# A change to a kernel

A Trainium2 kernel in Tile for eight cores. Each change is traced through the code before it is run; then its result is given, and at the end why.

## The inputs

From the reference program:

~~~python
D_MODEL = 2048
BATCH = 1
SEQ = 256
DEPTH = 1
GRID_W = 64
CTX_LEN = 256
D_MIX = D_MODEL
HEAD_DIM = 128
D_ATTN = D_MIX // 2
N_Q_HEADS = D_ATTN // HEAD_DIM
N_KV_HEADS = 2
Q_PER_KV = N_Q_HEADS // N_KV_HEADS
D_KV = N_KV_HEADS * HEAD_DIM
WINDOW = 128
BLOCK = 128
D_GMLP = D_MIX // 4
N_GMLP_HEADS = D_GMLP // HEAD_DIM
GMLP_CHUNK = 128
D_CONV = D_MIX - D_ATTN - D_GMLP
CONV_WIDTH = 31
Q_END = D_ATTN
K_END = Q_END + D_KV
V_END = K_END + D_KV
G_END = V_END + 2 * D_GMLP
D_IN = G_END + 2 * D_CONV
N_EXPERTS = 16
N_EXPERT_GROUPS = 4
EXPERTS_PER_GROUP = N_EXPERTS // N_EXPERT_GROUPS
TOP_K = 2
D_EXPERT = 1024
ROPE_THETA = 10000.0
EPS = 1e-6
NEG_INF = -1e30
kernel_name = 'hybrid_parallel_heads_dit_block'
_drawn_inputs = setup_float32
def setup_float32(seed: int = 0) -> dict:
    key = jax.random.key(0)
    ks = jax.random.split(key, 26)
    f32 = jnp.float32
    D = D_MODEL
    def nrm(k, shape, s):
        return jax.random.normal(k, shape, f32) * s
    return {
        'x': nrm(ks[0], (BATCH, SEQ, D), 1.0),
        'c': nrm(ks[1], (BATCH, D), 1.0),
        'ctx': nrm(ks[2], (BATCH, CTX_LEN, D), 1.0),
        'c_ctx': nrm(ks[3], (D,), 1.0),
        'w_mod': nrm(ks[4], (DEPTH, D, 6 * D), 0.5 * D ** -0.5),
        'b_mod': nrm(ks[5], (DEPTH, 6 * D), 0.02),
        'norm_mix_g': 1.0 + nrm(ks[6], (DEPTH, D), 0.02),
        'norm_ffn_g': 1.0 + nrm(ks[7], (DEPTH, D), 0.02),
        'w_in': nrm(ks[8], (DEPTH, D, D_IN), D ** -0.5),
        'w_out': nrm(ks[9], (DEPTH, D_MIX, D), D_MIX ** -0.5),
        'q_norm_g': 1.0 + nrm(ks[10], (DEPTH, HEAD_DIM), 0.02),
        'k_norm_g': 1.0 + nrm(ks[11], (DEPTH, HEAD_DIM), 0.02),
        'attn_sink': nrm(ks[12], (DEPTH, N_Q_HEADS), 0.5),
        'gmlp_ln_g': 1.0 + nrm(ks[13], (DEPTH, D_GMLP), 0.02),
        'gmlp_ln_b': nrm(ks[14], (DEPTH, D_GMLP), 0.02),
        'gmlp_w_s': nrm(ks[15], (DEPTH, N_GMLP_HEADS, GMLP_CHUNK, GMLP_CHUNK), GMLP_CHUNK ** -0.5),
        'gmlp_b_s': 1.0 + nrm(ks[16], (DEPTH, N_GMLP_HEADS, GMLP_CHUNK), 0.02),
        'conv_w': nrm(ks[17], (DEPTH, CONV_WIDTH, D_CONV), CONV_WIDTH ** -0.5),
        'conv_b': nrm(ks[18], (DEPTH, D_CONV), 0.02),
        'conv_ln_g': 1.0 + nrm(ks[19], (DEPTH, D_CONV), 0.02),
        'conv_ln_b': nrm(ks[20], (DEPTH, D_CONV), 0.02),
        'w_router': nrm(ks[21], (D, N_EXPERTS), D ** -0.5),
        'router_bias': nrm(ks[22], (N_EXPERTS,), 0.01),
        'w_gate': nrm(ks[23], (DEPTH, N_EXPERTS, D, D_EXPERT), D ** -0.5),
        'w_up': nrm(ks[24], (DEPTH, N_EXPERTS, D, D_EXPERT), D ** -0.5),
        'w_down': nrm(ks[25], (DEPTH, N_EXPERTS, D_EXPERT, D), D_EXPERT ** -0.5),
    }
def setup_float32(seed=0):
    import zlib
    import numpy as np
    out = dict(_drawn_inputs(seed))
    spreads = {}
    factors = {'norm_mix_g': 5.218,
     'q_norm_g': 24.207,
     'k_norm_g': 25.789,
     'attn_sink': 8.0,
     'gmlp_ln_g': 33.024,
     'gmlp_ln_b': 34.322,
     'gmlp_b_s': 32.171,
     'conv_b': 64.0,
     'conv_ln_g': 200.0,
     'conv_ln_b': 64.0,
     'norm_ffn_g': 8.0,
     'router_bias': 7.804}
    for name, (base, spread) in spreads.items():
        noise = np.random.default_rng([zlib.crc32(name.encode()), seed]).standard_normal(out[name].shape)
        drawn = base * np.exp(spread * noise) if base else spread * noise
        out[name] = __import__('jax').numpy.asarray(drawn.astype(out[name].dtype))
    for name, factor in factors.items():
        out[name] = (out[name] * factor).astype(out[name].dtype)
    return out
def setup_inputs():
    return {k: jnp.asarray(v).astype(jnp.bfloat16) for k, v in setup_float32(0).items()}
~~~

## The kernel

This version passes the check below. Parts that the changes do not touch are left out, as marked.

~~~python
from contextlib import ExitStack
import numpy as np
import ml_dtypes
from concourse import mybir
import concourse.bass as bass
BF = mybir.dt.bfloat16
F32 = mybir.dt.float32
ACT = mybir.ActivationFunctionType
ALU = mybir.AluOpType
AX = mybir.AxisListType
C8 = ("core_a", "core_b", "hbm")
GROUPS = [list(range(8))]
KB = 1024
EPS = 1e-6
def input_shard_spec():
    return {
        "w_in": (None, C8, None),
        "w_out": (None, None, C8),
        "w_gate": (None, C8, None, None),
        "w_up": (None, C8, None, None),
        "w_down": (None, C8, None, None),
        "gmlp_w_s": (None, ("core_a", "core_b"), None, None),
# ... lines 23 to 34 left out
def _tables():
# ... lines 36 to 49 left out
    iota = np.tile(i[None, :], (128, 1))
    id64 = np.concatenate([np.eye(64), np.eye(64)], 0)
    b = np.concatenate([np.eye(128), m0, m1, tri, iota, id64], 1).astype(ml_dtypes.bfloat16)
    sel = np.zeros((4, 256), np.float32)
    sel[0, :128] = sel[2, :128] = 1
# ... lines 55 to 62 left out
def kernel(tc, ins, outs):
    nc = tc.nc
    V, S, T, G, SP = nc.vector, nc.scalar, nc.tensor, nc.gpsimd, nc.sync
# ... lines 66 to 74 left out
    with tc.sbuf_pool(name="big", bufs=1) as big, tc.sbuf_pool(name="sm", bufs=1) as sm, \
            tc.psum_pool(name="ps", bufs=1) as pp:
        def at(shape, dt, name, off_kb):
            return big.tile(shape, dt, name=name, offset=int(off_kb * KB), tag=name)
        def st(shape, dt, name, tag=None):
            return sm.tile(shape, dt, name=name, tag=tag or name)
        def P(i, name, dt=F32):
            return pp.tile([128, 512 if dt == F32 else 1024], dt, name=name, tag=f"b{i}")
        def ag(out_t, in_ap, rep, name):
            with tc.collective(replica_groups=GROUPS, shared_outs=[out_t[:]], sems=1) as cc:
                (r,) = cc.sems
                inc = cc.remote_dma_broadcast_einops(out_t[:], in_ap, remote_sem=r, **rep)
                cc.wait_inc(r, inc, acquire=[out_t[:]])
        def dep(a, b):
            tc.add_manual_dep(a.ins, b.ins.name, mybir.DependencyInfo(
                mybir.DependencyClass.Sync, mybir.DependencyReason.DATA))
        AGK = dict(repeat="R p f -> S p R f")
        rowA = at([128, 2, 1280], BF, "rowA", 0)
        rowB = at([128, 2, 2304], BF, "rowB", 5)
        wiv = ins["w_in"][0, :, :].rearrange("(p j) c -> p j c", j=2)
        order = []
        def spq(**kw):
            d = SP.dma_start(**kw)
            if order:
                tc.add_manual_dep(d.ins, order[-1].ins.name, mybir.DependencyInfo(
                    mybir.DependencyClass.NoSync, mybir.DependencyReason.DATA))
            order.append(d)
            return d
        wmv = ins["w_mod"][0, :, :].rearrange("(r p j) (m c) -> p r j m c", r=8, j=2, m=6)
        def load_wm(m, off):
            t = at([128, 8, 2, 256], BF, f"wm{m}", off)
            for j in range(2):
                spq(out=t[:, :, j, :], in_=wmv[:, :, j, m, bass.ds(pid * 256, 256)])
            return t
        wm = {}
        wm[1] = load_wm(1, 14)
        wm[0] = load_wm(0, 22)
        vec = st([24, 256], BF, "vec")
        apid = S.partition_id()
        S.dma_start(out=vec[8:16, :], in_=ins["c"][0, :].rearrange("(r c) -> r c", r=8))
        S.dma_start(out=vec[16:24, :], in_=ins["c_ctx"][:].rearrange("(r c) -> r c", r=8))
        S.dma_start(out=vec[0:6, :], in_=ins["b_mod"][0, :].rearrange("(m c) -> m c", m=6)[:, bass.ds(apid * 256, 256)])
        S.dma_start(out=vec[6:7, :], in_=ins["norm_mix_g"][:, :])
        S.dma_start(out=vec[7:8, :], in_=ins["norm_ffn_g"][:, :])
        cb = st([128, 704], BF, "cb")
        S.dma_start(out=cb[:], in_=cb_d[:, :])
        cf = st([128, 768], F32, "cf")
        identb, mk0, mk1, tri, iota = (cb[:, 128 * i:128 * i + 128] for i in range(5))
        id64 = cb[:, 640:704]
        identf, swapf = cf[:, 0:128], cf[:, 128:256]
        cosT, sinT = cf[:, 256:512], cf[:, 512:768]
        SP.dma_start(out=rowA[:], in_=wiv[:, :, 0:1280])
        xt = at([128, 4, 2048], BF, "xt", 64)
        for tb in range(2):
            SP.dma_start(out=xt[:, tb, :], in_=ins["x"][0, 128 * tb:128 * tb + 128, :])
        cvec = st([37, 128], BF, "cvec")
        for d in range(2):
            sl = slice(64 * d, 64 * d + 64)
            SP.dma_start(out=cvec[0:31, sl], in_=ins["conv_w"][0, :, :])
            SP.dma_start(out=cvec[31:32, sl], in_=ins["conv_b"][:, :])
            SP.dma_start(out=cvec[32:33, sl], in_=ins["conv_ln_g"][:, :])
            SP.dma_start(out=cvec[33:34, sl], in_=ins["conv_ln_b"][:, :])
        SP.dma_start(out=cvec[34:35, :], in_=ins["q_norm_g"][:, :])
        SP.dma_start(out=cvec[35:36, :], in_=ins["k_norm_g"][:, :])
        SP.dma_start(out=cvec[36:37, :], in_=ins["k_norm_g"][:, :])
        gmr = st([128, 4, 128], BF, "gmr")
        rowB_dma = spq(out=rowB[:], in_=wiv[:, :, 1280:3584])
        ctx_dma = [spq(out=xt[:, 2 + tb, :], in_=ins["ctx"][0, 128 * tb:128 * tb + 128, :]) for tb in range(2)]
        spq(out=gmr[:, 2, :], in_=ins["gmlp_w_s"][0, 0, :, :])
        spq(out=cf[:], in_=cf_d[:, :])
        spq(out=gmr[:, 0, 0:64], in_=ins["gmlp_ln_g"][:, :].to_broadcast([128, 64]))
        spq(out=gmr[:, 0, 64:128], in_=ins["gmlp_ln_b"][:, :].to_broadcast([128, 64]))
        spq(out=gmr[:, 1, :], in_=ins["gmlp_b_s"][0, :, :].to_broadcast([128, 128]))
        spq(out=gmr[:, 3, 0:1], in_=ins["attn_sink"][:, :].to_broadcast([128, 1]))
        spq(out=gmr[:, 3, 16:32], in_=ins["router_bias"][:].unsqueeze(0).to_broadcast([128, 16]))
        stA = at([128, 8, 2, 256], BF, "stA", 32)
        stB = at([128, 8, 2, 384], BF, "stB", 40)
        def cpy(eng, stg, dst0, w, src0, per_dest):
            rv = rowA[:] if src0 < 1280 else rowB[:]
            src0 -= 0 if src0 < 1280 else 1280
            cp = eng.copy if eng is S else eng.tensor_copy
            for j in range(2):
                if per_dest:
                    cp(stg[:, :, j, dst0:dst0 + w], rv[:, j, src0:src0 + 8 * w].rearrange("p (s c) -> p s c", c=w))
                else:
                    for g in range(2):
                        cp(stg[:, 4 * g:4 * g + 4, j, dst0:dst0 + w],
                           rv[:, j, src0 + 128 * g:src0 + 128 * g + 128].unsqueeze(1).to_broadcast([128, 4, 128]))
        WA = at([128, 16, 256], BF, "WA", 128)
        WB = at([128, 16, 384], BF, "WB", 136)
        def a2a(dst, src):
            with tc.collective(replica_groups=GROUPS, shared_outs=[dst], sems=1) as cc:
                (r_,) = cc.sems
                inc = cc.remote_dma_broadcast_einops(dst, src, remote_sem=r_, rearrange="R p S c -> S p R c")
                cc.wait_inc(r_, inc, acquire=[dst])
        es = ExitStack()
        es.enter_context(tc.manual_schedule(engines={
            mybir.EngineType.PE, mybir.EngineType.DVE, mybir.EngineType.Activation, mybir.EngineType.Pool}))
        ones = st([128, 128], F32, "ones")
        V.memset(ones[:], 1.0)
        nhalf = st([128, 8], F32, "nhalf")
        G.memset(nhalf[:], -0.5)
        def rsq(a):
            G.tensor_tensor(a, a, nhalf[:, 0:a.shape[1]], ALU.pow)
        onesb = st([128, 128], BF, "onesb")
        V.memset(onesb[:], 1.0)
        pv = P(0, "pv", BF)
        for j in range(2):
            T.transpose(pv[:, 32 * j:32 * j + 24], vec[:, j::2], identb[0:24, 0:24])
        vT = st([128, 2, 24], F32, "vT")
        V.tensor_copy(vT[:], pv[:, 0:64].rearrange("p (j e) -> p j e", j=2)[:, :, 0:24])
        th = st([128, 2, 16], F32, "th")
        act(th[:], vT[:, :, 8:24], ACT.Tanh, scale=0.5)
        sc = st([128, 2, 16], F32, "sc")
        stt(sc[:], th[:], 1.0, vT[:, :, 8:24], ALU.add, ALU.mult)
        cm = st([128, 8, 2, 4], BF, "cm")
        for w in range(2):
            src = sc[:, :, 8 * w:8 * w + 8].rearrange("p j r -> p r j")
            ts(cm[:, :, :, w], src, 0.5, None, ALU.mult)
            stt(cm[:, :, :, 2 + w], src, 0.5, cm[:, :, :, w], ALU.mult, ALU.subtract)
        modf = st([128, 6, 2, 2], F32, "modf")
        def mod_mm(ms, bank):
            pm = P(bank, "pm")
            for m in ms:
                for j in range(2):
                    o = (m * 2 + j) * 4
                    for kt in (*range(0, 16, 2), *range(1, 16, 2)):
                        mm(pm[:, o:o + 4], lhsT=wm[m][:, kt // 2, kt % 2, j::2], rhs=cm[:, kt // 2, kt % 2, :],
                           start=(kt == 0), stop=(kt == 15))
            return pm
        def mod_ev(pm, ms):
            m0, m1 = min(ms), max(ms) + 1
            v = pm[:, 0:48].rearrange("p (m j f) -> p m j f", m=6, j=2)
            lo = st([128, 6, 2, 2], F32, "modlo")
            V.tensor_copy(lo[:, m0:m1], v[:, m0:m1, :, 2:4])
            tt(modf[:, m0:m1], v[:, m0:m1, :, 0:2], lo[:, m0:m1], ALU.add)
            bm = vT[:, :, m0:m1].rearrange("p j m -> p m j").unsqueeze(3).to_broadcast([128, m1 - m0, 2, 2])
            tt(modf[:, m0:m1], modf[:, m0:m1], bm, ALU.add)
        def warm(bank, n, lhs):
            pw = P(bank, "pw")
            for _ in range(n):
                mm(pw[0:lhs.shape[1], :], lhsT=lhs, rhs=cb[:, 128:640], start=True, stop=True)
        pm01 = mod_mm([0, 1], 5)
        mod_ev(pm01, [0, 1])
        e1s = st([128, 2, 4], F32, "e1s")
        gmix = vT[:, :, 6:7].to_broadcast([128, 2, 2])
        stt(e1s[:, :, 0::2], modf[:, 1], 1.0, gmix, ALU.add, ALU.mult)
        e1r = st([128, 8, 8], F32, "e1r")
        V.tensor_copy(e1s[:, :, 1::2], modf[:, 0])
        ag(e1r, e1s[:].rearrange("p a b -> p (a b)"), AGK, "e1")
        ev = e1r[:].rearrange("p r (j f) -> p (r j) f", j=2)
        cpy(V, stA, 0, 128, 0, True)
        cpy(V, stA, 128, 128, 1024, False)
        st_done = V.memset(ones[0:1, 0:1], 1.0)
        dep(rowB_dma, st_done)
        for d_ in ctx_dma:
            tc.add_manual_dep(d_.ins, rowB_dma.ins.name, mybir.DependencyInfo(
                mybir.DependencyClass.NoSync, mybir.DependencyReason.DATA))
        a2a(WA[:].rearrange("p (r j) c -> p r (j c)", j=2), stA[:].rearrange("p s j c -> p s (j c)"))
        xT = at([128, 16, 512], BF, "xT", 80)
        def xq(w, q, bank):
            px = P(bank, "px", BF)
            pv4 = px[:].rearrange("p (k b t) -> p k b t", k=4, b=2)
            for k in range(4):
                kt = 4 * q + k
                for b in range(2):
                    T.transpose(pv4[:, k, b, :], xt[:, 2 * w + b, 256 * (kt // 2) + kt % 2:256 * (kt // 2) + 256:2], identb)
            return px
        def xc(w, q, px):
            dst = xT[:, 4 * q:4 * q + 4, 256 * w:256 * w + 256]
            src = px[:].rearrange("p (k t) -> p k t", k=4)
            if q % 2:
                V.tensor_copy(dst, src)
            else:
                S.copy(dst, src)
        shm = st([128, 16, 4], BF, "shm")
        for q in range(4):
            xc(0, q, xq(0, q, 2 + q % 2))
        V.tensor_copy(shm[:, :, 0:2], ev[:, :, 1::2])
        tt(shm[:, :, 2:4], ev[:, :, 1::2], shm[:, :, 0:2], ALU.subtract)
        pcv = P(6, "pcv", BF)
        T.transpose(pcv[:, 0:37], cvec[:], identb[0:37, 0:37])
        nhi = at([128, 16, 512], BF, "nhi", 96)
        nlo = at([128, 16, 512], BF, "nlo", 112)
        def nhi_(w, kt):
            c = slice(256 * w, 256 * w + 256)
            act(nhi[:, kt, c], xT[:, kt, c], ACT.Copy, scale=ev[:, kt, 2 * w:2 * w + 1])
        onpool = ((4, 6, 8, 10, 12, 14), (3, 6, 9, 12, 15))
        def nlo_(w, kt):
            c = slice(256 * w, 256 * w + 256)
            a = ev[:, kt, 2 * w:2 * w + 1]
            if kt in onpool[w]:
                tp = at([128, 256], F32, f"ntmp{w}{kt}", (168, 10)[w] + onpool[w].index(kt) % 2)
                G.tensor_scalar(tp[:], xT[:, kt, c], a, None, ALU.mult)
                G.tensor_tensor(nlo[:, kt, c], tp[:], nhi[:, kt, c], ALU.subtract)
            else:
                return stt(nlo[:, kt, c], xT[:, kt, c], a, nhi[:, kt, c], ALU.mult, ALU.subtract)
        for kt in range(16):
            nhi_(0, kt)
        for kt in (0, 1, 2, 3, 4, 6, 5, 8, 7, 10):
            nlo_(0, kt)
        cpy(V, stB, 0, 64, 1536, True)
        cpy(V, stB, 64, 64, 2560, True)
        cpy(V, stB, 128, 128, 1280, False)
        cpy(V, stB, 256, 64, 2048, True)
        cpy(V, stB, 320, 64, 3072, True)
        a2a(WB[:].rearrange("p (r j) c -> p r (j c)", j=2), stB[:].rearrange("p s j c -> p s (j c)"))
        for kt in (12, 14, 9, 11, 13, 15):
            go = nlo_(0, kt)
        n0 = len(order)
        for m, o in ((3, 14), (4, 22), (2, 0), (5, 32)):
            wm[m] = load_wm(m, o)
        dep(order[n0], go)
        wo = at([128, 16, 256], BF, "wo", 148)
        wov = ins["w_out"][0, :, :]
        wr = st([128, 2, 16], BF, "wr")
        selt = st([4, 256], F32, "selt")
        ownm = st([128, 2, 16], F32, "ownm")
        iwt = st([128, 20], F32, "iwt")
        xown = st([128, 2, 256], BF, "xown")
        spq(out=selt[:], in_=sel_d[:, :])
        spq(out=wo[:, 0:8, :], in_=wov[0:1024, :].rearrange("(c p) f -> p c f", p=128))
        spq(out=wr[:], in_=ins["w_router"][:, :].rearrange("(p j) e -> p j e", j=2))
        spq(out=wo[0:64, 8:16, :], in_=wov[1024:1536, :].rearrange("(c p) f -> p c f", p=64))
        spq(out=ownm[:].rearrange("p a b -> p (a b)"), in_=own_d[bass.ds(pid, 1), :].to_broadcast([128, 32]))
        spq(out=iwt[:], in_=iw_d[:, :].to_broadcast([128, 20]))
        spq(out=wo[64:128, 8:16, :], in_=wov[1536:2048, :].rearrange("(c p) f -> p c f", p=64))
        spq(out=xown[:], in_=ins["x"][0, :, :].rearrange("(b p) c -> p b c", p=128)[:, :, bass.ds(pid * 256, 256)])
        gv_ = ins["w_gate"][0, :, :, :].rearrange("e (r p j) c -> e p r j c", r=8, j=2)
        uv_ = ins["w_up"][0, :, :, :].rearrange("e (r p j) c -> e p r j c", r=8, j=2)
        dv_ = ins["w_down"][0, :, :, :].rearrange("e (h p) c -> e p h c", p=128)
        chain, gate = [], []
        def pre(d, first):
            if len(chain) >= 2:
                dep(d, chain[-2])
            else:
                gate[:] = first or gate
                for x_ in gate:
                    dep(d, x_)
            chain.append(d)
        def load_gu(v, e, off, nm, first=(), qs=slice(0, 4)):
            tl = []
            for q in range(4)[qs]:
                t = at([128, 2, 2, 1024], BF, f"{nm}{e}{q}", off + 8 * q)
                pre(SP.dma_start(out=t[:], in_=v[e, :, 2 * q:2 * q + 2]), first)
                tl.append(t)
            return tl
        def load_dn(e, off, first=()):
            tl = []
            for q in range(4):
                t = at([128, 2, 2048], BF, f"dn{e}{q}", off + 8 * q)
                pre(SP.dma_start(out=t[:], in_=dv_[e, :, 2 * q:2 * q + 2, :]), first)
                tl.append(t)
            return tl
        zq, zk, mB = P(0, "zq"), P(1, "zk"), P(7, "mB")
        shc = st([128, 5, 2], F32, "shc")
        shs = st([128, 5, 4], F32, "shs")
        BL = ((WA, 0), (WA, 128), (WB, 0), (WB, 256), (WB, 128))
        def shifts(bs):
            for b in bs:
                w_, c0 = BL[b]
                for kt in range(16):
                    mm(mB[:, 4 * b:4 * b + 4], lhsT=w_[:, kt, c0:c0 + 128], rhs=shm[:, kt, :], start=(kt == 0), stop=(kt == 15))
            b0, b1 = bs[0], bs[-1] + 1
            V.tensor_copy(shs[:, b0:b1].rearrange("p a b -> p (a b)"), mB[:, 4 * b0:4 * b1])
            tt(shc[:, b0:b1], shs[:, b0:b1, 0:2], shs[:, b0:b1, 2:4], ALU.add)
        for kt in range(16):
            for i, n in enumerate((nhi, nlo)):
                fl = dict(start=(kt == 0 and i == 0), stop=(kt == 15 and i == 1))
                mm(zq[:, 0:256], lhsT=WA[:, kt, 0:128], rhs=n[:, kt, 0:256], **fl)
                mm(zk[:, 0:256], lhsT=WA[:, kt, 128:256], rhs=n[:, kt, 0:256], **fl)
        ss = st([128, 4], F32, "ss")
        rst = st([128, 4], F32, "rst")
        dgs = [None, None]
        prb = P(4, "prb")
        rb = st([128, 512], F32, "rb")
        def tnorm1(w, tbs):
            junk = at([128, 2048], BF, f"junk{tbs[0]}", (164, 44)[w])
            for tb in tbs:
                act(junk[:], xt[:, tb, :], ACT.Square, accum_out=ss[:, tb:tb + 1])
        def trst(w):
            c = slice(2 * w, 2 * w + 2)
            ts(rst[:, c], ss[:, c], 1.0 / 2048, EPS, ALU.mult, ALU.add)
            rsq(rst[:, c])
        def tnorm2(w):
            dgs[w] = at([128, 2, 128], F32, f"dg{w}", (170, 167)[w])
            for tb in (2 * w, 2 * w + 1):
                ts(dgs[w][:, tb - 2 * w, :], identf, rst[:, tb:tb + 1], None, ALU.mult)
        def tnorm3(w):
            c = slice(2 * w, 2 * w + 2)
            o = slice(256 * w, 256 * w + 256)
            mm(prb[:, o], lhsT=ones[:], rhs=dgs[w][:].rearrange("p a b -> p (a b)"), start=True, stop=True)
            S.copy(rb[:, o], prb[:, o])
        cvT = st([128, 37], F32, "cvT")
        gq = st([128, 1], F32, "gq")
        V.tensor_copy(cvT[:], pcv[:, 0:37])
        ts(gq[:], cvT[:, 34:35], float(128 ** -0.5), None, ALU.mult)
        shifts((0, 1))
        tnorm1(0, (0, 1))
        trst(0)
        diag = at([128, 16, 128], BF, "diag", 156)
        ypad = st([128, 288], BF, "ypad")
        G.memset(ypad[:], 0.0)
        tnorm2(0)
        yq = at([128, 256], F32, "yq", 164)
        yk = at([128, 512], F32, "yk", 165)
        sq = st([128, 256], F32, "sq")
        sk = st([128, 512], F32, "sk", tag="f2k")
        rqk = st([128, 6], F32, "rqk")
        dgk = at([128, 4, 128], F32, "dgk", 12)
        def kstat(cols, nm):
            n = len(cols)
            for i, (src, tb) in enumerate(cols):
                mm(mB[:, 400 + nm + i:401 + nm + i], lhsT=src[:, 128 * tb:128 * tb + 128], rhs=ones[:, 0:1], start=True, stop=True)
            ts(rqk[:, nm:nm + n], mB[:, 400 + nm:400 + nm + n], 1.0 / 128, EPS, ALU.mult, ALU.add)
            rsq(rqk[:, nm:nm + n])
        zg, zc, zgv = P(2, "zg"), P(3, "zc"), P(5, "zgv")
        h = slice(64, 128)
        def zcol(dst, c0, kts=range(16)):
            for kt in kts:
                for i, n in enumerate((nhi, nlo)):
                    mm(dst[:, 0:256], lhsT=WB[:, kt, c0:c0 + 128], rhs=n[:, kt, 0:256],
                       start=(kt == 0 and i == 0), stop=(kt == 15 and i == 1))
        def half(kts):
            for kt in kts:
                nhi_(1, kt)
        def half2(kts):
            for kt in kts:
                nlo_(1, kt)
        xc(1, 0, xq(1, 0, 5))
        zcol(zc, 256, range(0, 4))
        tnorm3(0)
        xc(1, 1, xq(1, 1, 6))
        half(range(0, 4))
        zcol(zc, 256, range(4, 8))
        tt(yq[:], zq[:, 0:256], rb[:, 0:256], ALU.mult)
        tt(yk[:, 0:256], zk[:, 0:256], rb[:, 0:256], ALU.mult)
        xc(1, 2, xq(1, 2, 2))
        half2(range(0, 4))
        half(range(4, 8))
        zcol(zc, 256, range(8, 12))
        xc(1, 3, xq(1, 3, 5))
        half2(range(4, 8))
        half(range(8, 12))
        zcol(zc, 256, range(12, 16))
        shifts((2, 3, 4))
        uca = st([128, 256], F32, "uca")
        cg = st([128, 256], F32, "cg")
        tt(cg[h], zc[h, 0:256], rb[h, 0:256], ALU.mult)
        ts(cg[h], cg[h], shc[h, 3, 0:1], None, ALU.add)
        tnorm1(1, (2,))
        act(cg[h], cg[h], ACT.Tanh, scale=0.5)
        for kt in range(12, 16):
            nhi_(1, kt)
        for kt in range(8, 16):
            nlo_(1, kt)
        G.memset(diag[:], 0.0)
        G.tensor_tensor(diag[:, :, 64:128], id64.unsqueeze(1).to_broadcast([128, 16, 64]),
                        cvT[:, 0:31:2].unsqueeze(2).to_broadcast([128, 16, 64]), ALU.mult)
        G.tensor_tensor(diag[:, 0:15, 0:64], id64.unsqueeze(1).to_broadcast([128, 15, 64]),
                        cvT[:, 1:31:2].unsqueeze(2).to_broadcast([128, 15, 64]), ALU.mult)
        act(sq[:], yq[:], ACT.Square, bias=shc[:, 0, 0:1])
        act(sk[:, 0:256], yk[:, 0:256], ACT.Square, bias=shc[:, 1, 0:1])
        tnorm1(1, (3,))
        for kt in range(16):
            for i, n in enumerate((nhi, nlo)):
                mm(zk[:, 256:512], lhsT=WA[:, kt, 128:256], rhs=n[:, kt, 256:512],
                   start=(kt == 0 and i == 0), stop=(kt == 15 and i == 1))
        ts(yq[:], yq[:], shc[:, 0, 0:1], gq[:], ALU.add, ALU.mult)
        ts(yk[:, 0:256], yk[:, 0:256], shc[:, 1, 0:1], cvT[:, 35:36], ALU.add, ALU.mult)
        psw = P(0, "psw")
        mm(psw[:, 0:256], lhsT=swapf, rhs=yq[:], start=True, stop=True)
        mm(psw[:, 256:512], lhsT=swapf, rhs=yk[:, 0:256], start=True, stop=True)
        zcol(zg, 0, range(8))
        dgv = st([128, 3, 128], F32, "dgv", tag="gmf")
        ts(dgv[0:64, 2, 0:64], identf[0:64, 0:64], shc[0:64, 3, 0:1], None, ALU.mult)
        trst(1)
        tmp = at([128, 512], F32, "tmp", 8)
        tt(tmp[:, 0:256], psw[:, 0:256], sinT, ALU.mult)
        tt(yq[:], yq[:], cosT, ALU.mult)
        tnorm2(1)
        tnorm3(1)
        zcol(zg, 0, range(8, 16))
        tt(tmp[:, 256:512], psw[:, 256:512], sinT, ALU.mult)
        tt(yk[:, 0:256], yk[:, 0:256], cosT, ALU.mult)
        tt(yk[:, 256:512], zk[:, 256:512], rb[:, 256:512], ALU.mult)
        act(sk[:, 256:512], yk[:, 256:512], ACT.Square, bias=shc[:, 1, 1:2])
        tt(yq[:], yq[:], tmp[:, 0:256], ALU.add)
        tt(yk[:, 0:256], yk[:, 0:256], tmp[:, 256:512], ALU.add)
        for w in range(2):
            ts(dgv[:, w, :], identf, shc[:, 4, w:w + 1], None, ALU.mult)
        tt(uca[:], zg[:, 0:256], rb[:, 0:256], ALU.mult)
        ts(uca[:], uca[:], shc[:, 2, 0:1], None, ALU.add)
        stt(uca[h], cg[h], 1.0, uca[h], ALU.add, ALU.mult)
        hi64 = st([128, 256], BF, "hi64")
        ts(hi64[h], uca[h], 0.5, None, ALU.mult)
        stt(ypad[h, 15:271], uca[h], 0.5, hi64[h], ALU.mult, ALU.subtract)
        V.tensor_copy(ypad[0:64, 15:271], hi64[h])
        pm34 = mod_mm([3, 4], 6)
        kstat([(sq, 0), (sq, 1), (sk, 0), (sk, 1), (sk, 2), (sk, 3)], 0)
        ts(yk[:, 256:512], yk[:, 256:512], shc[:, 1, 1:2], cvT[:, 35:36], ALU.add, ALU.mult)
        pcn = P(3, "pcn")
        for k in range(16):
            mm(pcn[:, 0:257], lhsT=diag[:, k, :], rhs=ypad[:, 2 * k:2 * k + 257], start=(k == 0), stop=(k == 15))
        mod_ev(pm34, [3, 4])
        e1bs = st([128, 2, 2], F32, "e1bs")
        stt(e1bs[:, :, 0:1], modf[:, 4, :, 0:1], 1.0, vT[:, :, 7:8], ALU.add, ALU.mult)
        V.tensor_copy(e1bs[:, :, 1:2], modf[:, 3, :, 0:1])
        e2s = st([128, 12], F32, "e2s")
        V.tensor_copy(e2s[:, 8:12], e1bs[:].rearrange("p a b -> p (a b)"))
        for tb in range(4):
            ts(dgk[:, tb, :], identf, rqk[:, 2 + tb:3 + tb], None, ALU.mult)
        mm(mB[:, 320:384], lhsT=ones[0:64, :], rhs=dgv[0:64, 2, 0:64], start=True, stop=True)
        mm(mB[:, 64:320], lhsT=ones[:], rhs=dgv[:, 0:2].rearrange("p a b -> p (a b)"), start=True, stop=True)
        for tb in range(2):
            for kt in range(16):
                for i, n in enumerate((nhi, nlo)):
                    mm(zgv[:, 64 * tb:64 * tb + 64], lhsT=n[:, kt, 128 * tb:128 * tb + 128], rhs=WB[:, kt, 256:320],
                       start=(kt == 0 and i == 0), stop=(kt == 15 and i == 1))
        yc = st([128, 2, 256], F32, "yc")
        V.tensor_copy(yc[h, 1, :], pcn[0:64, 1:257])
        stt(yc[h, 0, :], pcn[h, 0:256], cvT[h, 31:32], yc[h, 1, :], ALU.add, ALU.add)
        act(yc[h, 1, :], yc[h, 0, :], ACT.Square)
        svb = st([128, 384], F32, "svb")
        V.tensor_copy(svb[:, 0:320], mB[:, 64:384])
        pkr = P(2, "pkr")
        mm(pkr[:], lhsT=ones[:], rhs=dgk[:].rearrange("p a b -> p (a b)"), start=True, stop=True)
        sinkc = st([128, 1], F32, "sinkc")
        G.tensor_copy(sinkc[:], gmr[:, 3, 0:1])
        rbias = st([128, 16], F32, "rbias")
        G.tensor_copy(rbias[:], gmr[:, 3, 16:32])
        vg = st([128, 2, 64], F32, "vg")
        for tb in range(2):
            stt(vg[:, tb, :], zgv[:, 64 * tb:64 * tb + 64], rst[:, tb:tb + 1], svb[:, 256:320], ALU.mult, ALU.add)
        act(vg[:], vg[:], ACT.Gelu_apprx_tanh)
        act(uca[0:64, :], uca[0:64, :], ACT.Gelu_apprx_tanh)
        for tb in range(2):
            for w in range(2):
                i = 408 + 2 * tb + w
                mm(mB[:, i:i + 1], lhsT=yc[h, w, 128 * tb:128 * tb + 128], rhs=ones[h, 0:1], start=True, stop=True)
        V.tensor_copy(e2s[:, 4:8], mB[:, 408:412])
        vsq = st([128, 2, 64], F32, "vsq", tag="cg")
        tt(vsq[:], vg[:], vg[:], ALU.mult)
        e2v = e2s[:, 0:4].rearrange("p (t w) -> p t w", w=2)
        V.tensor_reduce(e2v[:, :, 0], vg[:], AX.X, ALU.add)
        V.tensor_reduce(e2v[:, :, 1], vsq[:], AX.X, ALU.add)
        e2r = st([128, 8, 12], F32, "e2r")
        ag(e2r, e2s[:], AGK, "e2")
        wrf = st([128, 2, 16], F32, "wrf")
        G.tensor_copy(wrf[:], wr[:])
        wr2 = st([128, 2, 16], F32, "wr2")
        e4s = st([128, 50], F32, "e4s")
        shreps = []
        shrp = st([128, 2, 128], F32, "shrp", tag="sq")
        for j in range(2):
            G.tensor_scalar(wr2[:, j, :], wrf[:, j, :], e1bs[:, j, 0:1], None, ALU.mult)
            shrep = shrp[:, j, :]
            G.tensor_scalar(shrep, ones[:], e1bs[:, j, 1:2], None, ALU.mult)
            shreps.append(shrep)
        gs = e2r[:, :, 8:12].rearrange("p r (j f) -> p r j f", j=2)
        tt(yk[:], yk[:], pkr[:], ALU.mult)
        mix = st([128, 3, 256], BF, "mix")
        pSs, mxs, pes = [], [], []
        for qb in range(2):
            pS = P(qb, "pS")
            lq = yq[:, 128 * qb:128 * qb + 128]
            mblk = 1 - qb
            mm(pS[:, 128 * mblk:128 * mblk + 128], lhsT=identb, rhs=(mk0, mk1)[qb], start=True, stop=False)
            mm(pS[:, 128 * mblk:128 * mblk + 128], lhsT=lq, rhs=yk[:, 128 * mblk:128 * mblk + 128], start=False, stop=True)
            mm(pS[:, 128 * qb:128 * qb + 128], lhsT=lq, rhs=yk[:, 128 * qb:128 * qb + 128], start=True, stop=True)
            mm(pS[:, 256:512], lhsT=lq, rhs=yk[:, 256:512], start=True, stop=True)
            pSs.append(pS)
        zv = P(6, "zv")
        vt = at([128, 4, 128], BF, "vt", 171)
        for tb in range(4):
            for kt in range(16):
                mm(zv[:, 128 * tb:128 * tb + 128], lhsT=nhi[:, kt, 128 * tb:128 * tb + 128], rhs=WB[:, kt, 128:256],
                   start=(kt == 0), stop=(kt == 15))
        pm25 = mod_mm([2, 5], 5)
        gmf = st([128, 3, 128], F32, "gmf")
        G.tensor_copy(gmf[:, 0:2, :], gmr[:, 0:2, :])
        def smax(qb):
            pS = pSs[qb]
            mx = st([128, 4], F32, f"mx{qb}")
            V.reduce_max(mx[:, 0:1], pS[:], axis=AX.X)
            rqc = rqk[:, qb:qb + 1]
            ts(mx[:, 0:1], mx[:, 0:1], rqc, sinkc[:], ALU.mult, ALU.max)
            ts(mx[:, 0:1], mx[:, 0:1], -1.0, None, ALU.mult)
            pe = at([128, 512], F32, f"pe{qb}", (167, 8)[qb])
            act(pe[:], pS[:], ACT.Exp, bias=mx[:, 0:1], scale=rqc, accum_out=mx[:, 1:2])
            act(mx[:, 2:3], sinkc[:], ACT.Exp, bias=mx[:, 0:1])
            mxs.append(mx)
            pes.append(pe)
        def snorm(qb):
            mx = mxs[qb]
            tt(mx[:, 3:4], mx[:, 1:2], mx[:, 2:3], ALU.add)
            V.reciprocal(mx[:, 3:4], mx[:, 3:4])
            pb = at([128, 512], BF, f"pb{qb}", (169, 10)[qb])
            ts(pb[:], pes[qb][:], mx[:, 3:4], None, ALU.mult)
            return pb
        smax(0)
        smax(1)
        s2 = st([128, 2, 2, 2], F32, "s2")
        e2_done = V.tensor_reduce(s2[:].rearrange("p a b c -> p (a b c)"), e2r[:, :, 0:8].rearrange("p r f -> p f r"), AX.X, ALU.add)
        mu = st([128, 2, 2], F32, "mu")
        var = st([128, 2, 2], F32, "var")
        ts(mu[:], s2[:, :, :, 0], 1.0 / 512, None, ALU.mult)
        tt(var[:], mu[:], mu[:], ALU.mult)
        stt(var[:], s2[:, :, :, 1], 1.0 / 512, var[:], ALU.mult, ALU.subtract)
        ts(var[:], var[:], 0.0, EPS, ALU.max, ALU.add)
        rsq(var[:].rearrange("p a b -> p (a b)"))
        chain[:] = []
        g0 = load_gu(gv_, 0, 64, "g", [e2_done], slice(0, 3))
        pb0 = snorm(0)
        pb1 = snorm(1)
        mr = st([128, 2], F32, "mr")
        tt(mr[:], mu[:, 1, :], var[:, 1, :], ALU.mult)
        dg2 = st([128, 4, 128], F32, "dg2", tag="sq2")
        for tb in range(2):
            ts(dg2[:, tb, :], identf, var[:, 1, tb:tb + 1], None, ALU.mult)
            ts(dg2[:, 2 + tb, :], identf, mr[:, tb:tb + 1], None, ALU.mult)
        pr2 = P(3, "pr2")
        mm(pr2[:], lhsT=ones[:], rhs=dg2[:].rearrange("p a b -> p (a b)"), start=True, stop=True)
        for tb in range(4):
            stt(vt[:, tb, :], zv[:, 128 * tb:128 * tb + 128], rst[:, tb:tb + 1],
                svb[:, 0:128] if tb < 2 else svb[:, 128:256], ALU.mult, ALU.add)
        mod_ev(pm25, [2])
        mod_ev(pm25, [5])
        dg3 = st([128, 4, 128], F32, "dg3", tag="f2k")
        for i, m in enumerate((2, 5)):
            for j in range(2):
                G.tensor_scalar(dg3[:, 2 * i + j, :], identf, modf[:, m, j, 0:1], None, ALU.mult)
        po = P(4, "po")
        def pv_(qb, pb):
            pt = P((2, 6)[qb], "pt", BF)
            for b in range(4):
                T.transpose(pt[:, 128 * b:128 * b + 128], pb[:, 128 * b:128 * b + 128], identb)
            pts = at([128, 512], BF, f"pts{qb}", (170, 11)[qb])
            S.copy(pts[:], pt[:, 0:512])
            return pts
        def pvm(qb, pts):
            for b in range(4):
                mm(po[:, 128 * qb:128 * qb + 128], lhsT=vt[:, b, :], rhs=pts[:, 128 * b:128 * b + 128],
                   start=(b == 0), stop=(b == 3))
# ... lines 619 to 625 left out
        for tb in range(2):
            ts(vg[:, tb, :], vg[:, tb, :], mu[:, 0, tb:tb + 1], var[:, 0, tb:tb + 1], ALU.subtract, ALU.mult)
        tt(vg[:], vg[:], gmf[:, 0, 0:64].unsqueeze(1).to_broadcast([128, 2, 64]), ALU.mult)
        tt(vg[:], vg[:], gmf[:, 0, 64:128].unsqueeze(1).to_broadcast([128, 2, 64]), ALU.add)
        pvm(1, pts1)
        pmx = P(5, "pmx")
# ... lines 632 to 640 left out
        tt(yc[h, 0, :], yc[h, 0, :], pr2[h, 256:512], ALU.subtract)
        ts(yc[h, 0, :], yc[h, 0, :], cvT[h, 32:33], cvT[h, 33:34], ALU.mult, ALU.add)
        act(yc[h, 1, :], yc[h, 0, :], ACT.Tanh, scale=0.5)
        l = slice(0, 64)
        gmt = st([128, 2, 128], F32, "gmt", tag="cg")
        tt(gmt[l], pmx[l, 0:256].rearrange("p (b t) -> p b t", b=2), gmf[l, 1, :].unsqueeze(1).to_broadcast([64, 2, 128]), ALU.add)
        g2d = gmt[l].rearrange("p b t -> p (b t)")
        tt(g2d, g2d, uca[l, :], ALU.mult)
# ... lines 649 to 696 left out
        L = st([128, 50], F32, "L")
# ... lines 698 to 717 left out
        slf = sl[:].rearrange("p t g i -> p t (g i)")
        tt(slf, scr[:], rbias[:].unsqueeze(1).to_broadcast([128, 2, 16]), ALU.add)
        cmp = st([128, 2, 4, 4, 4], F32, "cmp")
        ceq = st([128, 2, 4, 4, 4], F32, "ceq")
# ... lines 722 to 727 left out
        for tb in range(2):
            other = sl[:, tb].unsqueeze(2).to_broadcast([128, 4, 4, 4])
            mine = sl[:, tb].unsqueeze(3).to_broadcast([128, 4, 4, 4])
            tt(cmp[:, tb], other, mine, ALU.is_gt)
            tt(ceq[:, tb], other, mine, ALU.is_equal)
        w44 = iwt[:, 0:16].rearrange("p (a b) -> p a b", a=4)
        for tb in range(2):
            tt(ceq[:, tb], ceq[:, tb], w44.unsqueeze(1).to_broadcast([128, 4, 4, 4]), ALU.mult)
        tt(cmp[:], cmp[:], ceq[:], ALU.add)
        V.tensor_reduce(cnt[:], cmp[:], AX.X, ALU.add)
# ... lines 738 to 740 left out
        gcm, gce = cmp[:, :, 0], ceq[:, :, 0]
        go = gsc[:].unsqueeze(2).to_broadcast([128, 2, 4, 4])
        gi = gsc[:].unsqueeze(3).to_broadcast([128, 2, 4, 4])
        tt(gcm, go, gi, ALU.is_gt)
        tt(gce, go, gi, ALU.is_equal)
        tt(gce, gce, w44.unsqueeze(1).to_broadcast([128, 2, 4, 4]), ALU.mult)
        tt(gcm, gcm, gce, ALU.add)
        V.tensor_reduce(gm[:], gcm, AX.X, ALU.add)
        ts(gm[:], gm[:], 0.5, None, ALU.is_lt)
        selb = st([128, 2, 16], BF, "selb")
        gmb = gm[:].unsqueeze(3).to_broadcast([128, 2, 4, 4])
        tt(selb[:].rearrange("p t (g i) -> p t g i", g=4), ohg, gmb, ALU.mult)
        tt(ohg, ohg, gmb, ALU.mult)
# ... lines 754 to 759 left out
        V.reciprocal(m1[:, 6:8], m1[:, 6:8])
        tt(scr[:], scr[:], m1[:, 6:8].unsqueeze(2).to_broadcast([128, 2, 16]), ALU.mult)
        rk1 = st([128, 2, 16], F32, "rk1")
        stt(rk1[:].rearrange("p a b -> p (a b)"), prk[:, 0:32], 1.0, oh1[:].rearrange("p a b -> p (a b)"), ALU.add, ALU.mult)
        ro = st([128, 2, 2, 2], F32, "ro")
        big4 = st([128, 2, 2, 16], F32, "big4")
        ob = ownm[:].unsqueeze(1).to_broadcast([128, 2, 2, 16])
        for w, src in enumerate((rk1, scr)):
            tt(big4[:], src[:].unsqueeze(2).to_broadcast([128, 2, 2, 16]), ob, ALU.mult)
            V.tensor_reduce(ro[:, w], big4[:], AX.X, ALU.add)
        ts(ro[:, 0], ro[:, 0], -1.0, None, ALU.add)
# ... lines 771 to 781 left out
        for kt in range(16):
# ... lines 783 to 812 left out
        def gateup(e, w, kts=range(16)):
            for kt in kts:
                t = gu[e][w][kt // 4]
                for hf in range(2):
                    mm(pgu[e][2 * w + hf][:], lhsT=Xg[:, kt, 128 * e:128 * e + 128],
                       rhs=t[:, (kt // 2) % 2, kt % 2, 512 * hf:512 * hf + 512], start=(kt == 0), stop=(kt == 15))
        def silu(e):
            sil = at([128, 1024], F32, f"sil{e}", 140)
            for hf in range(2):
                c = slice(512 * hf, 512 * hf + 512)
                act(sil[:, c], pgu[e][hf][:], ACT.Tanh, scale=0.5)
                stt(sil[:, c], sil[:, c], 1.0, pgu[e][hf][:], ALU.add, ALU.mult)
                stt(hids[e][:, c], sil[:, c], 0.5, pgu[e][2 + hf][:], ALU.mult, ALU.mult)
        def htrans(e):
            pT = P(4 * e, "pT", BF)
            for k in range(8):
                T.transpose(pT[:, 128 * k:128 * k + 128], hids[e][:, 128 * k:128 * k + 128], identb)
            S.copy(hidT[e][:, 0:512], pT[:, 0:512])
            V.tensor_copy(hidT[e][:, 512:1024], pT[:, 512:1024])
# ... lines 832 to 841 left out
        def yev(e, b, p):
            if b % 2:
                S.copy(y[e][:, 512 * b:512 * b + 512], p[:])
            else:
                V.tensor_copy(y[e][:, 512 * b:512 * b + 512], p[:])
        py = [P(b, "py") for b in range(4)]
# ... lines 848 to 855 left out
        py = [P(4 + b, "py") for b in range(4)]
        def down1(k, b):
            mm(py[b][:], lhsT=hidT[1][:, 128 * k:128 * k + 128], rhs=dn[1][k // 2][:, k % 2, 512 * b:512 * b + 512],
               start=(k == 0), stop=(k == 7))
# ... lines 860 to 864 left out
        def scat(tb, b, e, pz):
            mm(pz[:], lhsT=Gt[:, e, 128 * tb:128 * tb + 128], rhs=y[e][:, 512 * b:512 * b + 512], start=(e == 0), stop=(e == 1))
        def zev(tb, par, pz, b=None):
            b = par if b is None else b
            dst = ysend[tb][:, 2 * b:2 * b + 2, :]
            src = pz[:].rearrange("p (s c) -> p s c", s=2)
            if par % 2:
                S.copy(dst, src)
            else:
                V.tensor_copy(dst, src)
        for b in range(4):
            scat(0, b, 0, pz0[b])
        def fin1(b):
            scat(0, b, 1, pz0[b])
            p_ = P(4 + b, "pz")
            scat(1, b, 0, p_)
            scat(1, b, 1, p_)
            zev(0, b, pz0[b])
            zev(1, b + 1, p_, b)
# ... lines 884 to 977 left out
~~~

## The check

Each version is built for the chip and then run in the instruction-level simulator with its race detector on. The run must end, and the outputs must be finite and agree with the reference within bounds. A version can fail by a data race, a semaphore race, a deadlock, NaN or inf, wrong values, a read of memory that it has not written, or a refusal by the build. The simulator fills memory that was never written with NaN and refuses most reads of bytes that still belong to an earlier tile. Tile gives a tile its slot at its first write; tiles of one tag take their slots in the order in which the code first writes them, while other ready work may be reordered; a deadlock over slots is found when the kernel is built.

## Change 1, to the kernel above

~~~diff
--- before.py
+++ after.py
@@ -259,7 +259,7 @@
         def nhi_(w, kt):
             c = slice(256 * w, 256 * w + 256)
             act(nhi[:, kt, c], xT[:, kt, c], ACT.Copy, scale=ev[:, kt, 2 * w:2 * w + 1])
-        onpool = ((4, 6, 8, 10, 12, 14), (3, 6, 9, 12, 15))
+        onpool = ((6, 10, 13), (12, 15))
         def nlo_(w, kt):
             c = slice(256 * w, 256 * w + 256)
             a = ev[:, kt, 2 * w:2 * w + 1]
@@ -271,7 +271,7 @@
                 return stt(nlo[:, kt, c], xT[:, kt, c], a, nhi[:, kt, c], ALU.mult, ALU.subtract)
         for kt in range(16):
             nhi_(0, kt)
-        for kt in (0, 1, 2, 3, 4, 6, 5, 8, 7, 10):
+        for kt in (0, 1, 2, 3, 6, 4, 5, 10):
             nlo_(0, kt)
         cpy(V, stB, 0, 64, 1536, True)
         cpy(V, stB, 64, 64, 2560, True)
@@ -279,7 +279,7 @@
         cpy(V, stB, 256, 64, 2048, True)
         cpy(V, stB, 320, 64, 3072, True)
         a2a(WB[:].rearrange("p (r j) c -> p r (j c)", j=2), stB[:].rearrange("p s j c -> p s (j c)"))
-        for kt in (12, 14, 9, 11, 13, 15):
+        for kt in (13, 7, 8, 9, 11, 12, 14, 15):
             go = nlo_(0, kt)
         n0 = len(order)
         for m, o in ((3, 14), (4, 22), (2, 0), (5, 32)):
@@ -369,13 +369,23 @@
         gq = st([128, 1], F32, "gq")
         V.tensor_copy(cvT[:], pcv[:, 0:37])
         ts(gq[:], cvT[:, 34:35], float(128 ** -0.5), None, ALU.mult)
-        shifts((0, 1))
         tnorm1(0, (0, 1))
         trst(0)
         diag = at([128, 16, 128], BF, "diag", 156)
         ypad = st([128, 288], BF, "ypad")
         G.memset(ypad[:], 0.0)
+        G.memset(diag[:], 0.0)
+        px1 = [xq(1, q, (5, 6, 2, 3)[q]) for q in range(4)]
+        xc(1, 0, px1[0])
+        xc(1, 1, px1[1])
         tnorm2(0)
+        tnorm3(0)
+        xc(1, 2, px1[2])
+        xc(1, 3, px1[3])
+        G.tensor_tensor(diag[:, :, 64:128], id64.unsqueeze(1).to_broadcast([128, 16, 64]),
+                        cvT[:, 0:31:2].unsqueeze(2).to_broadcast([128, 16, 64]), ALU.mult)
+        G.tensor_tensor(diag[:, 0:15, 0:64], id64.unsqueeze(1).to_broadcast([128, 15, 64]),
+                        cvT[:, 1:31:2].unsqueeze(2).to_broadcast([128, 15, 64]), ALU.mult)
         yq = at([128, 256], F32, "yq", 164)
         yk = at([128, 512], F32, "yk", 165)
         sq = st([128, 256], F32, "sq")
@@ -401,22 +411,13 @@
         def half2(kts):
             for kt in kts:
                 nlo_(1, kt)
-        xc(1, 0, xq(1, 0, 5))
-        zcol(zc, 256, range(0, 4))
-        tnorm3(0)
-        xc(1, 1, xq(1, 1, 6))
-        half(range(0, 4))
-        zcol(zc, 256, range(4, 8))
+        zcol(zc, 256)
         tt(yq[:], zq[:, 0:256], rb[:, 0:256], ALU.mult)
         tt(yk[:, 0:256], zk[:, 0:256], rb[:, 0:256], ALU.mult)
-        xc(1, 2, xq(1, 2, 2))
-        half2(range(0, 4))
-        half(range(4, 8))
-        zcol(zc, 256, range(8, 12))
-        xc(1, 3, xq(1, 3, 5))
-        half2(range(4, 8))
+        half(range(0, 8))
+        half2((0, 1, 2, 12, 3, 15, 4, 5, 6, 7))
         half(range(8, 12))
-        zcol(zc, 256, range(12, 16))
+        shifts((0, 1))
         shifts((2, 3, 4))
         uca = st([128, 256], F32, "uca")
         cg = st([128, 256], F32, "cg")
@@ -426,13 +427,8 @@
         act(cg[h], cg[h], ACT.Tanh, scale=0.5)
         for kt in range(12, 16):
             nhi_(1, kt)
-        for kt in range(8, 16):
+        for kt in (8, 9, 10, 11, 13, 14):
             nlo_(1, kt)
-        G.memset(diag[:], 0.0)
-        G.tensor_tensor(diag[:, :, 64:128], id64.unsqueeze(1).to_broadcast([128, 16, 64]),
-                        cvT[:, 0:31:2].unsqueeze(2).to_broadcast([128, 16, 64]), ALU.mult)
-        G.tensor_tensor(diag[:, 0:15, 0:64], id64.unsqueeze(1).to_broadcast([128, 15, 64]),
-                        cvT[:, 1:31:2].unsqueeze(2).to_broadcast([128, 15, 64]), ALU.mult)
         act(sq[:], yq[:], ACT.Square, bias=shc[:, 0, 0:1])
         act(sk[:, 0:256], yk[:, 0:256], ACT.Square, bias=shc[:, 1, 0:1])
         tnorm1(1, (3,))
~~~

### Trace

1. The hunks in order.
 - `onpool` becomes `((6, 10, 13), (12, 15))`: which `nlo` slices go to Pool, and the offsets of the `ntmp` scratch tiles.
 - The first list of `nlo_(0, kt)` becomes `(0, 1, 2, 3, 6, 4, 5, 10)`.
 - The second becomes `(13, 7, 8, 9, 11, 12, 14, 15)`; `go` is its last result.
 - `shifts((0, 1))` leaves its place; the `diag` memset and products, the four `xq(1, q, ...)` into banks 5, 6, 2, 3, their `xc`, and `tnorm3(0)` move up.
 - The interleaved block becomes one `zcol(zc, 256)`, `half(range(0, 8))`, `half2((0, 1, 2, 12, 3, 15, 4, 5, 6, 7))`, `half(range(8, 12))`, then both `shifts`.
 - The late `nlo_(1, kt)` list becomes `(8, 9, 10, 11, 13, 14)`, and the old `diag` fill is removed.

2. Scratch for window 0. Each `ntmp` is 256 fp32, which is 1 KiB. The index parity puts `ntmp06` at 168, `ntmp010` at 169 and `ntmp013` at 168 again. Both users of 168 have their writer and reader on Pool, with kt=6 finished in the code before kt=13, so the release of the first precedes the second. `dg0` begins at 170 and `junk0` covers 164 to 168, so neither is touched.

3. Scratch for window 1. `ntmp112` sits at 10 and `ntmp115` at 11. `rowB` covered 5 to 14, and its last readers are the `cpy(V, stB, ...)` lines, all earlier in the code. `wm[2]` ends at 8, `tmp` spans 8 to 10 and `dgk` begins at 12. There is no overlap with a tile still in use.

4. Does window 0 still cover all sixteen kt? The first list gives 0, 1, 2, 3, 4, 5, 6, 10; the second gives 7, 8, 9, 11, 12, 13, 14, 15. That is sixteen without repeats. All sixteen `nhi_(0, kt)` precede them. The last is kt=15, which is not in `(6, 10, 13)`, so `nlo_` takes the branch with `return stt(...)` and `go` is an instruction. `dep(order[n0], go)` receives a valid object.

5. Banks of the new transposes. Each bf16 `px` tile holds 1024 elements, 2 KiB, one bank. Bank 5 last held `pm01`, read in `mod_ev(pm01, [0, 1])`. Bank 6 held `pcv`, read by `V.tensor_copy(cvT[:], pcv[:, 0:37])` above the new lines. Banks 2 and 3 held the window-0 `px` tiles for q=2 and q=3, evacuated by `xc` long before. The transposes therefore wait only on earlier instructions.
 Next owners: `zc` takes bank 3 at its first write in `zcol(zc, 256)`, after `xc(1, 3, px1[3])`; `zg` and `zgv` write banks 2 and 5 later still; `pm34` takes bank 6 later. No wait cycle arises.

6. Could the early `tnorm3(0)` stall in a circle? PE issues 32 transposes and then the `prb` matmul. DVE does `xc(1, 1)`, then `tnorm2(0)`, then `xc(1, 3)`. `tnorm2(0)` needs `rst`, finished by Pool's `rsq` in `trst(0)`. ACT does `xc(1, 0)`, the `rb` copy, then `xc(1, 2)`. Every edge points to something earlier in the code, so the chain ends. `rb[:, 0:256]` is complete before `tt(yq[:], zq[:, 0:256], rb[:, 0:256], ALU.mult)`.

7. The moved `shifts((0, 1))`. It writes `mB` columns 0 to 8, and `shifts((2, 3, 4))` writes 8 to 20. On bank 7 each accumulation group runs to `stop` before the next `start`. The Trainium skill's PSUM page says `first_mm` clears written-bits and not data, so earlier columns keep their sums. Between the calls DVE reads the bank into `shs`; Tile orders same-bank accesses of two engines within a tile. The first reader of blocks 0 and 1, `act(sq[:], yq[:], ACT.Square, bias=shc[:, 0, 0:1])`, comes after both calls.

8. The earlier `diag` fill. `G.memset(diag[:], 0.0)` precedes both products on Pool. They read `id64` and `cvT`, and `cvT` has been written by DVE. The tile occupies 156 to 160, above `wo`, which ends at 156. Its consumer, the `pcn` loop, remains later. The inputs exist under the right names.

9. Window 1 residuals against their `nhi` producers. `half(range(0, 8))` emits `nhi_(1, 0)` through `nhi_(1, 7)`. Then `half2` runs 0, 1, 2, and its fourth trip is kt=12. As 12 is in `onpool[1]`, the Pool branch runs:
 `G.tensor_scalar(tp[:], xT[:, kt, c], a, None, ALU.mult)`
 `G.tensor_tensor(nlo[:, kt, c], tp[:], nhi[:, kt, c], ALU.subtract)`
 with `c` equal to columns 256 to 512. The first line is sound, because `xc(1, 3)` filled `xT[:, 12:16, 256:512]`. The second needs `nhi[:, 12, 256:512]`.
 Who has written that? `nhi_(0, 12)` wrote columns 0 to 256 only. `half(range(8, 12))` follows `half2` and stops at 11. The writer is `for kt in range(12, 16): nhi_(1, kt)`, which follows the `cg` Tanh, well below.

10. Can a dependency rescue this? Tile derives edges from the order in which accesses are traced. The read is traced before the write, so the edge is write-after-read: ACT's `nhi_(1, 12)` waits for Pool, and Pool waits for nothing. The same happens on the sixth trip, kt=15. The remaining trips 3 to 7 use slices from `half(range(0, 8))`, and the late list `(8, 9, 10, 11, 13, 14)` follows all its producers. Exactly two slices are read too early.

11. What is in those bytes? `nhi` occupies 96 to 112 KiB; no printed earlier tile covers that range, with `xT` ending at 96 and `nlo` starting at 112. Columns 256 to 512 of kt=12 and kt=15 have therefore never been written, and the simulator holds NaN there. Left alone, `nlo[:, 12, 256:512]` becomes NaN, and the loop filling `zk[:, 256:512]` carries it into the context keys.

12. Weighing. The slots, banks and queue orders above close without a cycle, so the forecast is that the build succeeds. The early read is certain on every schedule and is met at Pool's subtraction for kt=12, before any output. Its nature is a read of unwritten `nhi` bytes; NaN further on is the consequence and the main alternative label. The version is forecast to fail by a read of memory that was never written.

Verdict before the run: it reads memory that it has not written, or goes out of bounds (chance of passing: 3 in 100).

### Result

The version read memory that it had not written, or went out of bounds.

~~~text
concourse.bass_interp.WorkerFailure: Worker process crashed during simulation: 1 (exit code 1), 3 (exit code 1), 4 (exit code 1), 5 (exit code 1), 6 (exit code 1), 7 (exit code 1), 8 (exit code 1)
Worker 1 raised RuntimeError: Attempt to read data for sbuf tensor nhi_313 (id: 33) accessed memory that's uninitialized
(The other workers' errors are in this exception's `raised`, and on stderr.)
~~~

## Trying a fix

Step 9 found this fault: the message's uninitialized tensor `nhi_313` is `nhi`, read in `half2` for kt=12, then kt=15. A repair must emit both `nhi_(1, kt)` first. Adding them to the preceding `half` keeps the early Pool work; delaying the residuals would undo it.

~~~diff
--- before.py
+++ after.py
@@ -415,5 +415,5 @@
         tt(yq[:], zq[:, 0:256], rb[:, 0:256], ALU.mult)
         tt(yk[:, 0:256], zk[:, 0:256], rb[:, 0:256], ALU.mult)
-        half(range(0, 8))
+        half((0, 1, 2, 3, 4, 5, 6, 7, 12, 15))
         half2((0, 1, 2, 12, 3, 15, 4, 5, 6, 7))
         half(range(8, 12))
@@ -426,5 +426,5 @@
         tnorm1(1, (2,))
         act(cg[h], cg[h], ACT.Tanh, scale=0.5)
-        for kt in range(12, 16):
+        for kt in (13, 14):
             nhi_(1, kt)
         for kt in (8, 9, 10, 11, 13, 14):
~~~

`xc(1, 3, px1[3])` has already filled `xT` for kt=12 to 15, so the two earlier writes have their inputs. Window 1 still gets sixteen `nhi` and sixteen `nlo` slices, each once and producer first. No tile or space is added, and ACT waits only on earlier work. What remains is a fault that the early crash hid, in the moved `shifts`, transposes or `diag`; their banks and orders close on a recount. Chance of passing: 90 in 100.

The patched version passed the check.

The patched code traces the writer of every `nhi` slice before its reader, and the run confirms that the simulator no longer meets an unwritten slice; the patched version was not run on a chip. The patch cures the fault. It keeps both residuals early on Pool and gives up only the place of `nhi_(1, 12)` and `nhi_(1, 15)` behind `half(range(8, 12))` on ACT. No printed place shows the same slip. No run tested the moved `shifts`, transposes or `diag` fill alone.

## Why change 1 failed

The deciding rule is that Tile orders accesses by the sequence in which the code traces them: a write traced after a read can only wait for that read and never supplies it. The rule is Tile's tracking of dependencies by traced accesses; the code's order shows where it applies, and the message names the unwritten tensor `nhi`. In the original kernel the late `nhi_` loop preceded `for kt in range(8, 16): nlo_(1, kt)`, which protected both slices.

On a chip (not run) nothing makes Pool wait for these ACT writes, so stale bytes would enter `nlo` and, through it, the context keys in `zk[:, 256:512]`: harm.

The trace in hindsight. The forecast was right by the right cause; steps 9 and 10 decided it and hold. Recounted: the two window-0 lists hold eight entries each and cover sixteen; `ntmp06` and `ntmp013` share 168, `ntmp112` lies at 10 and `ntmp115` at 11; four `xq` calls make 32 transposes. The failing run shows that the build succeeds. Step 11's NaN path was not reached, since the read itself was refused. The patched version passed, so the moved parts that steps 5 to 8 cleared hid no second fault that the check finds.

To carry over. When a list of slices is reordered or split, check for each index, whichever engine runs it, that its producer's call for the same column half is traced before the consumer; a producer of the other half does not count.
